# A change to a kernel

A Trainium2 kernel in Tile. Each change is traced through the code before it is run; then its result is given, and at the end why.

## The inputs

From the reference program:

~~~python
D_MODEL = 2048
BATCH = 1
SEQ = 256
DEPTH = 1
HEAD_DIM = 64
Q_CHUNK = 128
A_CONFIGS = ((128, 1), (512, 4), (2048, 16))
N_A_GROUPS = len(A_CONFIGS)
A_HEADS_PER_GROUP = 4
A_HEADS = N_A_GROUPS * A_HEADS_PER_GROUP
A_BLOCK = 128
B_HEADS = 8
MOBA_BLOCK = 256
MOBA_TOPK = 3
C_KV_HEADS = 3
C_GROUP = 4
C_HEADS = C_KV_HEADS * C_GROUP
CMP_STRIDE = 16
CMP_LEN = 2 * CMP_STRIDE
CMP_HIDDEN = 128
SLC_BLOCK = 64
SLC_TOPN = 16
WIN = 512
FORCE_SCORE = 1e9
N_HEADS = A_HEADS + B_HEADS + C_HEADS
MIX_WIDTH = N_HEADS * HEAD_DIM
A_WIDTH = 3 * A_HEADS * HEAD_DIM
B_WIDTH = 3 * B_HEADS * HEAD_DIM
C_Q_WIDTH = C_HEADS * HEAD_DIM
C_KV_WIDTH = 6 * C_KV_HEADS * HEAD_DIM
C_GATE_WIDTH = 3 * C_HEADS
IN_WIDTH = A_WIDTH + B_WIDTH + C_Q_WIDTH + C_KV_WIDTH + C_GATE_WIDTH
D_FF = 5632
CONV_WIDTH = 3
N_BUCKETS = 32
T5_MAX_DIST = 2048
EPS = 1e-6
NEG = -1e30
Q_SCALE = HEAD_DIM ** -0.5
kernel_name = "hybrid_dilated_moba_nsa_convffn"
_drawn_inputs = setup_inputs
def setup_inputs(seed: int = 0) -> dict:
    key = jax.random.key(seed)
    ks = jax.random.split(key, 14)
    nrm = jax.random.normal
    f32 = jnp.float32
    return {
        "x": nrm(ks[0], (BATCH, SEQ, D_MODEL), f32),
        "rel_table": 0.5 * nrm(ks[1], (N_HEADS, N_BUCKETS), f32),
        "w_in": nrm(ks[2], (DEPTH, D_MODEL, IN_WIDTH), f32) * D_MODEL ** -0.5,
        "w_out": nrm(ks[3], (DEPTH, MIX_WIDTH, D_MODEL), f32) * MIX_WIDTH ** -0.5,
        "cmp_w1": nrm(ks[4], (DEPTH, 2, CMP_LEN * HEAD_DIM, CMP_HIDDEN), f32) * (CMP_LEN * HEAD_DIM) ** -0.5,
        "cmp_w2": nrm(ks[5], (DEPTH, 2, CMP_HIDDEN, HEAD_DIM), f32) * CMP_HIDDEN ** -0.5,
        "cmp_pe": 0.5 * nrm(ks[6], (DEPTH, 2, CMP_LEN, HEAD_DIM), f32),
        "norm_attn": 1.0 + 0.05 * nrm(ks[7], (DEPTH, D_MODEL), f32),
        "norm_mlp": 1.0 + 0.05 * nrm(ks[8], (DEPTH, D_MODEL), f32),
        "w_up": nrm(ks[9], (DEPTH, D_MODEL, 2 * D_FF), f32) * D_MODEL ** -0.5,
        "conv_w": nrm(ks[10], (DEPTH, CONV_WIDTH, 2 * D_FF), f32) * CONV_WIDTH ** -0.5,
        "conv_b": 0.02 * nrm(ks[11], (DEPTH, 2 * D_FF), f32),
        "w_down": nrm(ks[12], (DEPTH, D_FF, D_MODEL), f32) * D_FF ** -0.5,
        "norm_final": 1.0 + 0.05 * nrm(ks[13], (D_MODEL,), f32),
    }
def setup_inputs(seed=0):
    import zlib
    import numpy as np
    out = dict(_drawn_inputs(seed))
    spreads = {}
    factors = {'norm_attn': 3.355, 'conv_b': 3.863, 'norm_mlp': 3.653}
    for name, (base, spread) in spreads.items():
        noise = np.random.default_rng([zlib.crc32(name.encode()), seed]).standard_normal(out[name].shape)
        drawn = base * np.exp(spread * noise) if base else spread * noise
        out[name] = __import__('jax').numpy.asarray(drawn.astype(out[name].dtype))
    for name, factor in factors.items():
        out[name] = (out[name] * factor).astype(out[name].dtype)
    return out
~~~

## The kernel

This version passes the check below. Parts that the changes do not touch are left out, as marked.

~~~python
import math
from contextlib import ExitStack
import numpy as np
import concourse.bass as bass
import concourse.tile as tile
from concourse import mybir
from concourse.masks import make_identity
from concourse._compat import with_exitstack
F32 = mybir.dt.float32
F32R = mybir.dt.float32r
AF = mybir.ActivationFunctionType
ALU = mybir.AluOpType
AX = mybir.AxisListType
P = 128
S = 256
D = 2048
NK = D // P
HD = 64
DFF = 5632
NF = DFF // P
EPS = 1e-6
BIG = 1e30
NB = 32
MAXD = 2048
NCMP = 15
NH = 2 * 17 + NCMP
CHUNK = 1024
RAW_BUFS, SPLIT_BUFS = 4, 5
NO = 14
TAIL = D - NO * P
KEPT = NK * 2 * S // TAIL
FULL_BUFS, KEY_BUFS, QUERY_BUFS, PTS_BUFS = 1, 9, 12, 6
GA = 768
OFF_B = 2304
OFF_C = 3840
OFF_KV = OFF_C + 768
OFF_G = OFF_KV + 1152
def _cols(start, n=HD):
    return list(range(start, start + n))
def _kv(i, kv):
    return _cols(OFF_KV + i * 192 + kv * HD)
def _plan():
    fm, names = [], {}
    def add(name, cols):
        assert len(cols) == P
        names[name] = len(fm)
        fm.append(cols)
    kvs = [(0, 0), (0, 1), (0, 2), (1, 0), (1, 1), (1, 2), (2, 0), (2, 1), (2, 2), (4, 0), (4, 1), (4, 2)]
    for u in range(6):
        add(f"ckv{u}", _kv(*kvs[2 * u]) + _kv(*kvs[2 * u + 1]))
    for p in range(6):
        add(f"cq{p}", _cols(OFF_C + p * P, P))
    for sp in range(2):
        for g in range(3):
            for j, c in enumerate("qk"):
                add(f"a{c}{g}{sp}", _cols(g * GA + j * 256 + sp * P, P))
    for p in range(4):
        for j, c in enumerate("qk"):
            add(f"b{c}{p}", _cols(OFF_B + j * 512 + p * P, P))
    tm = {
        "c": sum((_kv(3, kv) for kv in range(3)), []) + sum((_kv(5, kv) for kv in range(3)), []) + _cols(OFF_G, 36),
        "a0": sum((_cols(g * GA + 512, P) for g in range(3)), []),
        "a1": sum((_cols(g * GA + 512 + P, P) for g in range(3)), []),
        "b": _cols(OFF_B + 1024, 512),
    }
    return fm, names, tm
_FM, _NAMES, _TM = _plan()
_TMOFF = {}
_o = 0
for _k, _v in _TM.items():
    _TMOFF[_k] = _o
    _o += NK * len(_v)
_TMLEN = _o
@with_exitstack
def trunk(ctx, tc, xT, wfm, wtm, wout, wup, wdown, wlast, gT, w1, w2, pe, relT, convp, onehot, maskc, cmask, vbmask, out, out_t):
    nc = tc.nc
    V, A, T, G, DMA = nc.vector, nc.scalar, nc.tensor, nc.gpsimd, nc.sync.dma_start
    cp = ctx.enter_context(tc.tile_pool(name="const", bufs=1))
    wp = ctx.enter_context(tc.tile_pool(name="w", bufs=SPLIT_BUFS))
    mm = ctx.enter_context(tc.tile_pool(name="mm", bufs=3, space=bass.MemoryType.PSUM))
    dr = ctx.enter_context(tc.tile_pool(name="dr", bufs=1, space=bass.MemoryType.DRAM))
    ones = cp.tile([P, P], F32, name="ones")
    V.memset(ones, 1.0)
    ident = cp.tile([P, P], F32, name="ident")
    make_identity(nc, ident)
    GX = 3 * NK
    gx = cp.tile([P, GX + NK * S], F32, name="gx")
    gv = gx[:, :GX].rearrange("p (a k) -> p a k", a=3)
    x = gx[:, GX:].rearrange("p (k s) -> p k s", k=NK)
    warm = cp.tile([P, 1], F32, name="warm")
    def warm_sqrt(src):
        A.activation(warm, src, AF.Sqrt)
    warm_sqrt(ones[:, :1])
    idle = mm.tile([P, 512], F32, name="mm")
    for _ in range(6):
        T.matmul(idle[:, :P], ones, ones, start=True, stop=True)
    def split_w(src, n, before=None, raw=None, load=DMA):
        if before:
            before()
        raw = wp.tile([P, CHUNK], F32, name="raw", bufs=RAW_BUFS) if raw is None else raw()
        if src is not None:
            dst = raw[:, :n]
            load(dst if len(src.shape) == 2 else dst.rearrange("p (u c) -> p u c", u=src.shape[1]), src)
        wh = wp.tile([P, CHUNK], F32R, name="wh")
        A.copy(wh[:, :n], raw[:, :n])
        wl = wp.tile([P, CHUNK], F32R, name="wl")
        V.tensor_tensor(wl[:, :n], raw[:, :n], wh[:, :n].bitcast(F32), ALU.subtract)
        return wh, wl
    class Weights:
        def __init__(self, jobs, lead):
            self.jobs, self.at, self.lead, self.ready = jobs, 0, lead, []
        def get(self):
            while self.at < len(self.jobs) and len(self.ready) < self.lead:
                self.ready.append(split_w(*self.jobs[self.at]))
                self.at += 1
            return self.ready.pop(0)
    class Rms:
        def __init__(self, sums):
            self.ps = ps = mm.tile([P, 512], F32, name="mm")
            for tt in range(2):
                for i, q in enumerate(sums):
                    T.matmul(ps[:, tt:tt + 1], q[:, tt * P:(tt + 1) * P], ones[:, :1], start=i == 0, stop=i == len(sums) - 1)
            var = cp.tile([P, 2], F32, name="var")
            V.tensor_scalar(var, ps[:, :2], 1.0 / D, EPS, ALU.mult, ALU.add)
            r = self.r = cp.tile([P, 2], F32, name="rtok")
            A.activation(r, var, AF.Sqrt)
            V.reciprocal(r, r)
            t = cp.tile([P, 2], F32, name="rtmp")
            V.scalar_tensor_tensor(t, var, -0.5, r, ALU.mult, ALU.mult)
            V.tensor_mul(t, t, r)
            V.scalar_tensor_tensor(r, t, 1.5, r, ALU.add, ALU.mult)
        def spread(self, keep=True):
            ps = self.ps
            for tt in range(2):
                T.matmul(ps[:, S + tt * P:S + (tt + 1) * P], self.r[:, tt:tt + 1].to_broadcast([P, P]), ident, start=True, stop=True)
            if not keep:
                return ps[:, S:]
            rb = cp.tile([P, S], F32, name="rbc")
            V.tensor_copy(rb, ps[:, S:])
            return rb
    def split_x(gi, kts, xx):
        for kt in kts:
            A.activation(xx[:, kt, 0, :], x[:, kt, :], AF.Copy, scale=gv[:, gi, kt:kt + 1])
            V.scalar_tensor_tensor(xx[:, kt, 1, :], x[:, kt, :], gv[:, gi, kt:kt + 1], xx[:, kt, 0, :].bitcast(F32), ALU.mult, ALU.subtract)
    xx = cp.tile([P, NK, 2, S], F32R, name="xx")
    def product(ps, a, b, m, start, stop):
        def high():
            T.matmul(ps, a, m.rearrange("p c s -> p (c s)"), start=start, stop=stop)
        if start:
            high()
        T.matmul(ps[:, :S], b, m[:, 0, :], start=False, stop=False)
        if not start:
            high()
    def product_in_one(ps, a, b, m, start, stop):
        T.matmul(ps[:, :S], a, m[:, 0, :], start=start, stop=False)
        T.matmul(ps[:, :S], a, m[:, 1, :], start=False, stop=False)
        T.matmul(ps[:, :S], b, m[:, 0, :], start=False, stop=stop)
    def products(ps, w, n, kt0, m, start, stop, one=product):
        wh, wl = w
        for i in range(n):
            one(ps, wh[:, i * P:(i + 1) * P], wl[:, i * P:(i + 1) * P], m[:, kt0 + i], start and i == 0, stop and i == n - 1)
    def gather(pool, ps, bufs):
        t = pool.tile([P, S], F32, name="low", bufs=bufs)
        A.copy(t, ps[:, S:])
        V.tensor_tensor(t, ps[:, :S], t, ALU.add)
        return t
    with tc.tile_pool(name="sc", bufs=2, space=bass.MemoryType.PSUM) as scp, \
            tc.tile_pool(name="pt", bufs=2, space=bass.MemoryType.PSUM) as ptp, \
            tc.tile_pool(name="op", bufs=1, space=bass.MemoryType.PSUM) as opp, \
            tc.tile_pool(name="at", bufs=1) as ap, tc.tile_pool(name="rot", bufs=2) as rp:
        jobs = []
        def fm_jobs(name):
            u = _NAMES[name]
            for c in range(2):
                jobs.append((wfm[u, :, c * CHUNK:(c + 1) * CHUNK], CHUNK))
        def tm_jobs(name):
            n = 2 * len(_TM[name])
            for c in range(8):
                o = _TMOFF[name] + c * n
                jobs.append((wtm[:, o:o + n], n))
        order = [("t", "c")] + [("f", f"cq{p}") for p in range(6)]
        for sp in range(2):
            order += [("f", f"a{c}{g}{sp}") for g in range(3) for c in "qk"] + [("t", f"a{sp}")]
        order += [("f", f"b{c}{p}") for p in range(4) for c in "qk"]
        order.insert(len(order) - 8, ("t", "b"))
        ssq = cp.tile([P, S], F32, name="ssq2")
        acc = ap.tile([P, 4, S], F32, name="acc", tag="vb")
        def squares(a, b):
            if b <= 4:
                A.activation(acc[:, a:b, :], x[:, a:b, :], AF.Square)
                return
            for o in range(a, b, 2):
                sq = rp.tile([P, 2, S], F32, name="k", bufs=KEY_BUFS)
                A.activation(sq, x[:, o:o + 2, :], AF.Square)
                part = acc[:, o % 4:o % 4 + 2, :]
                V.tensor_tensor(part, part, sq, ALU.add)
        def x_load(*cuts):
            def go():
                for a, b in zip(cuts, cuts[1:]):
                    i, j = GX * (a > 0) + a * S, GX + b * S
                    DMA(gx[:, i:j], xT[:, i:j])
                    split_x(0, range(a, b), xx)
            return go
        blocks = [(0, 3, 0, 1, (0, 1)), (3, 3, 0, 1, None), (0, 3, 1, 1, (1, 2)), (3, 3, 1, 1, None), (0, 4, 2, 2, (2, 4)), (4, 2, 2, 2, None)]
        for g in range(1, 4):
            cuts = (4 * g, 4 * g + 4) if g == 1 else (4 * g, 4 * g + 2, 4 * g + 4)
            blocks += [(0, 2, 4 * g, 4, cuts), (2, 2, 4 * g, 4, None), (4, 2, 4 * g, 4, None)]
        for u, nu, kt, nk, cuts in blocks:
            src = wfm[u:u + nu, :, kt * P:(kt + nk) * P].rearrange("u p c -> p u c")
            jobs.append((src[:, 0, :] if nu == 1 else src, nu * nk * P, x_load(*cuts) if cuts else None)
                        + ((lambda: rp.tile([P, 384], F32, name="p", bufs=6), A.dma_start if (u, kt) == (0, 0) else DMA) if kt < 2 else ()))
        for kind, name in order:
            (fm_jobs if kind == "f" else tm_jobs)(name)
        for o in range(NK):
            jobs.append((wout[0, o, :, :768], 768))
            jobs.append((wout[0, o, :, 768:1536], 768))
        for o in range(0, NK, 2):
            jobs.append((wout[1, o // 2, :, :1024], 1024))
        wq = Weights(jobs, 3)
        st = {}
        def norm(n):
            st["rbc"] = n.spread()
            rt = st["rt"] = ap.tile([P, 2, 2], F32, name="rt2")
            V.tensor_copy(rt[:, :, 0], n.r)
            V.tensor_scalar_mul(rt[:, :, 1], n.r, -1.0)
        flip = ap.tile([P, P], F32, name="flip")
        relt = ap.tile([NB, NB], F32, name="relt")
        G.dma_start(relt, relT)
        oneh = rp.tile([NB, 384], F32, name="sb")
        G.dma_start(oneh, onehot)
        mc = rp.tile([NB, 384], F32, name="p", bufs=6)
        G.dma_start(mc, maskc)
        cm = ap.tile([P, 2, 2, 16], F32, name="cm")
        G.dma_start(cm, cmask)
        vbm = ap.tile([P, 4, 2], F32, name="vbm")
        G.dma_start(vbm, vbmask)
        pet = ap.tile([P, 2, 16], F32, name="pet")
        G.dma_start(pet, pe)
        w2t = ap.tile([P, 2, P], F32, name="w2t", tag="ob")
        G.dma_start(w2t, w2)
        table = dr.tile([NB, 384], F32, name="table")
        def biases():
            V.tensor_copy(flip, ident[:, ::-1])
            ps = opp.tile([P, 512], F32, name="o")
            T.matmul(ps[:NB, :384], relt, oneh, start=True, stop=True)
            rs = rp.tile([NB, 384], F32, name="p", bufs=6)
            V.scalar_tensor_tensor(rs, ps[:NB, :384], -1.0, mc, ALU.mult, ALU.add)
            G.dma_start(table, rs)
        def bias_tile(h):
            t = rp.tile([P, 2 * P], F32, name="bias", bufs=3)
            row = table[h:h + 1, 0:256]
            G.dma_start(t, bass.AP(tensor=row.tensor, offset=row.offset, ap=[[1, P], [1, 256]]))
            return t
        def half(i):
            return slice(64 * i, 64 * i + 64)
        def turned(t):
            return t.rearrange("p (b c) -> p b c", c=P)[:, :, ::-1]
        K2 = [ap.tile([P, 3, 272], F32, name=f"k2_{i}", tag=f"va{i}") for i in range(2)]
        qs, ks = {}, {}
        vt = {}
        def evac(name, ps):
            rbc = st["rbc"]
            full = gather(rp, ps, FULL_BUFS)
            if name[:3] == "ckv" and int(name[3]) < 3:
                u = int(name[3])
                for hf in range(2):
# ... lines 267 to 273 left out
            if name[1] == "q":
                for hf in range(2):
                    a, b = half(hf), half(1 - hf)
                    q = qs[name, hf] = rp.tile([P, S], F32R, name="q", bufs=QUERY_BUFS)
# ... lines 278 to 280 left out
                    V.scalar_tensor_tensor(to[1], src, -(HD ** -0.5), to[0].bitcast(F32), ALU.mult, ALU.subtract)
                return
            for hf in range(2):
                key = ("c",) + divmod(2 * (int(name[3]) - 3) + hf, 3) if name[0] == "c" else (name, hf)
                a, b = half(hf), half(1 - hf)
                k = ks[key] = rp.tile([P, 2, S], F32R, name="k", bufs=KEY_BUFS)
                A.copy(k[a, 0, :], full[a, :])
                A.copy(k[b, 0, :], full[a, :])
                V.tensor_tensor(k[a, 1, :], full[a, :], k[a, 0, :].bitcast(F32), ALU.subtract)
                A.copy(k[b, 1, :], k[a, 1, :].bitcast(F32))
        def clear():
            for t in K2:
                G.memset(t, 0.0)
        def fm_unit(name):
            ps = mm.tile([P, 512], F32, name="mm")
            for c in range(2):
                products(ps, wq.get(), 8, 8 * c, xx, c == 0, c == 1)
                yield
            evac(name, ps)
        def first_units():
            pss = [pool.tile([P, 512], F32, name=n) for pool, n in
                   ((mm, "mm"), (opp, "o"), (scp, "sc"), (scp, "sc"), (mm, "mm"), (ptp, "pt"))]
            for u, nu, kt, nk, _ in blocks:
                if (u, kt) == (0, 12):
                    clear()
                    squares(8, 12)
                    squares(12, 16)
                    V.tensor_tensor(acc[:, :2, :], acc[:, :2, :], acc[:, 2:, :], ALU.add)
                    V.tensor_tensor(ssq, acc[:, 0, :], acc[:, 1, :], ALU.add)
                    n = Rms([ssq])
                if u == 0 and kt in (4, 8):
                    for o in range(kt - 4, kt, 2):
                        squares(o, o + 2)
                w = wq.get()
                if u == 4 and kt > 2:
                    i = kt // 4 - 1
                    for j in ((0,), (1,), (2, 3))[i]:
                        DMA(w1t[:, j, :], w1[j // 2, :, j % 2 * 1024:j % 2 * 1024 + 1024])
                for j in range(nu):
                    products(pss[u + j], tuple(t[:, nk * P * j:nk * P * (j + 1)] for t in w), nk, kt, xx, kt == 0, kt == 12)
                    if kt == 12:
                        if u + j == 0:
                            norm(n)
                        evac(f"ckv{u + j}", pss[u + j])
        def tm_group(name):
            n = len(_TM[name])
            pss = [mm.tile([P, 512], F32, name="mm") for _ in range(2)]
            for c in range(8):
                wh, wl = wq.get()
                for i in range(2):
                    kt = 2 * c + i
                    a, b = wh[:, i * n:(i + 1) * n], wl[:, i * n:(i + 1) * n]
                    for tt in range(2):
                        ts = slice(tt * P, tt * P + P)
                        T.matmul(pss[tt][:, :n], xx[:, kt, 0, ts], a, start=kt == 0, stop=False)
                        T.matmul(pss[tt][:, :n], xx[:, kt, 1, ts], a, start=False, stop=False)
                        T.matmul(pss[tt][:, :n], xx[:, kt, 0, ts], b, start=False, stop=kt == NK - 1)
                yield
            nv = n - n % P
            v = vt[name] = ap.tile([P, 2, nv], F32, name=f"v_{name}", tag=f"v{name}")
            rt = st["rt"]
            if name == "c":
                ge = st["gate"] = ap.tile([P, 2, 36], F32, name="gate")
# ... lines 344 to 353 left out
        def compress():
            ups = ptp.tile([P, 512], F32, name="pt")
            for i in range(2):
                k2 = K2[i][:, :, 16:256].rearrange("p h (b l) -> p h b l", l=16)
                V.tensor_tensor(k2, k2, pet[:, i, :].unsqueeze(1).unsqueeze(1).to_broadcast([P, 3, 15, 16]), ALU.add)
            for l in range(16):
                for i in range(2):
                    T.matmul(ups[i * 64:i * 64 + NH, :P], K2[i].rearrange("p h c -> p (h c)")[:, 16 + l:16 + l + 16 * NH - 15:16],
                             w1t[:, 2 * i + l // 8, l % 8 * P:(l % 8 + 1) * P], start=l == 0, stop=l == 15)
            hs = rp.tile([P, P], F32, name="bias", bufs=3)
            G.memset(hs, 0.0)
            for i in range(2):
                A.copy(hs[i * 64:i * 64 + NH, :], ups[i * 64:i * 64 + NH, :P])
            yield
            hps = ptp.tile([P, 512], F32, name="pt")
            T.transpose(hps[:, :P], hs, ident)
            oo.append(ap.tile([P, 12, 2, S], F32R, name="oo", tag="oo"))
            hT = ap.tile([P, 2, 51], F32, name="hT")
            V.memset(hT, 0.0)
            hid = hT[:, :, :NH]
            A.copy(hid, hps[:, :P].rearrange("p (i n) -> p i n", i=2)[:, :, :NH])
            t = rp.tile([P, 2, NH], F32, name="p", bufs=6)
            V.tensor_mul(t, hid, hid)
            V.tensor_scalar(t, t, 0.044715, 1.0, ALU.mult, ALU.add)
            V.tensor_mul(t, t, hid)
            th = rp.tile([P, 2, NH], F32, name="pts", bufs=PTS_BUFS)
            A.activation(th, t, AF.Tanh, scale=math.sqrt(2.0 / math.pi))
            V.tensor_scalar(th, th, 0.5, 0.5, ALU.mult, ALU.add)
            V.tensor_mul(hid, th, hid)
            yield
            hr = ap.tile([P, 12, 16], F32, name="hr")
            V.memset(hr, 0.0)
            for h in range(3):
                V.tensor_copy(hr[:, 4 * h:4 * h + 4, :NCMP], hT[:, 1, 17 * h:17 * h + NCMP].unsqueeze(1).to_broadcast([P, 4, NCMP]))
            yield
            ps = ptp.tile([P, 512], F32, name="pt")
            T.matmul(ps[:, :51], w2t[:, 0, :], hT[:, 0, :], start=True, stop=True)
            T.matmul(ps[:, 128:256], hr[:, :8, :].rearrange("p h n -> p (h n)"), w2t[:, 1, :], start=True, stop=True)
            T.matmul(ps[:64, 256:384], hr[:, 8:, :].rearrange("p h n -> p (h n)"), w2t[:, 1, :], start=True, stop=True)
            kc = cmp["k"] = ap.tile([P, 3, 32], F32R, name="kc")
            src = ps[:, :51].rearrange("p (h n) -> p h n", n=17)[:, :, :16]
            A.copy(kc[:, :, :16], src)
            V.tensor_tensor(kc[:, :, 16:], src, kc[:, :, :16].bitcast(F32), ALU.subtract)
            big = cmp["big"] = ap.tile([P, 8, P], F32, name="cvals", tag="vb")
            vb = cmp["vb"] = [big[:, :4, :], big[:64, 4:6, :]]
            for j, (r, n) in enumerate(((P, 4), (64, 2))):
                src = ps[:r, 128 + 128 * j:256 + 128 * j].rearrange("p (c e) -> p c e", c=2)
                for p in range(n):
                    V.tensor_tensor(vb[j][:, p, :].rearrange("p (c e) -> p c e", c=2), src,
                                    vbm[:r, p, :].unsqueeze(2).to_broadcast([r, 2, HD]), ALU.mult)
            yield
        def cmp_attention():
            ge = st["gate"].rearrange("p t g -> p (t g)")
            ps = ptp.tile([P, 512], F32, name="pt")
            T.matmul(ps[:, :72], flip, ge, start=True, stop=True)
            V.tensor_copy(ge, ps[:, :72])
            sm = rp.tile([P, 2, 12, 16], F32, name="sb")
            for tt in range(2):
                sps = scp.tile([P, 512], F32, name="sc")
# ... lines 413 to 418 left out
            mn = ap.tile([P, 24], F32, name="cmn")
            V.tensor_reduce(mn, sm2, AX.X, ALU.min)
            V.tensor_tensor(sm2, sm2, mn.unsqueeze(2).to_broadcast([P, 24, 16]), ALU.subtract)
            e = rp.tile([P, 2, 12, 16], F32, name="p", bufs=6)
# ... lines 423 to 427 left out
            den = ap.tile([P, 24], F32, name="cden")
# ... lines 429 to 435 left out
            tp = ptp.tile([P, 512], F32, name="pt")
# ... lines 437 to 439 left out
            pc = cmp["pc"] = [cmp["big"][:, 6:8, :].rearrange("p a b -> p (a b)"), ap.tile([64, S], F32, name="pc1")]
# ... lines 441 to 444 left out
            def __init__(self, q, key, v, col, h, group, hf):
                self.q, self.key, self.v, self.col, self.h, self.group, self.hf = q, key, v, col, h, group, hf
        def scores(n):
            n.bias = st[n.h]
            n.s = scp.tile([P, 512], F32, name="sc")
            q = qs[n.q, n.hf]
            k = ks[n.key]
            T.matmul(n.s[:, :S], q[:, :P], k[:, :, :P], start=True, stop=True)
            for c in range(2):
                T.matmul(n.s[:, S:], q[:, P:], k[:, c, :], start=c == 0, stop=c == 1)
        def ahead(insts, j):
            for i in insts[j:j + 3]:
                if i.h not in st:
                    st[i.h] = bias_tile(i.h)
        def softmax(n):
            sb = rp.tile([P, 384], F32, name="sb")
            n.nm = rp.tile([P, 2], F32, name="nm", bufs=8)
            n.den = rp.tile([P, 2], F32, name="den", bufs=8)
            n.p = rp.tile([P, 384], F32, name="p", bufs=6)
# ... lines 464 to 467 left out
            if n.group != "a":
                n.f = rp.tile([P, 2], F32, name="f", bufs=8)
# ... lines 470 to 475 left out
        def mix(three):
            m = rp.tile([P, 2], F32, name="mixm")
            V.tensor_tensor(m, three[0].nm, three[1].nm, ALU.min)
            V.tensor_tensor(m, m, three[2].nm, ALU.min)
            w = rp.tile([P, 3, 2], F32, name="mixw")
# ... lines 481 to 483 left out
            s = rp.tile([P, 3, 2], F32, name="mixs")
            for g, n in enumerate(three):
                V.scalar_tensor_tensor(s[:, g, :], n.den, 1e-30, w[:, g, :], ALU.max, ALU.mult)
            t = rp.tile([P, 2], F32, name="mixt")
# ... lines 488 to 490 left out
            for g, n in enumerate(three):
                n.f = rp.tile([P, 2], F32, name="f", bufs=8)
                V.tensor_tensor(n.f, t, w[:, g, :], ALU.mult)
        def scale(n):
            V.tensor_scalar_mul(n.p[:, :P], n.p[:, :P], n.f[:, 0:1])
            V.tensor_scalar_mul(n.p[:, P:], n.p[:, P:], n.f[:, 1:2])
        def turn(n):
            n.t = ptp.tile([P, 512], F32, name="pt")
            T.transpose(n.t[:, :P], n.p[:, :P], ident)
            T.transpose(n.t[:, P:S], n.p[:, P:S], ident)
            T.transpose(n.t[:, S:384], n.p[:, S:384], ident)
            n.ts = rp.tile([P, 384], F32, name="pts", bufs=PTS_BUFS)
            A.copy(n.ts.rearrange("p (b c) -> p b c", c=P), turned(n.t[:, :384]))
        def values(heads):
            o = opp.tile([P, 512], F32, name="o")
            one = heads[0].group in "sw"
            if one:
                p = (heads[0].h - 20) // 2
                T.matmul(o[:, :S], cmp["vb"][p // 4][:, p % 4, :], cmp["pc"][p // 4], start=True, stop=False)
            lo, hi = slice(0, P), slice(P, S)
            for i in range(len(heads) - 2, -1, -2):
                if one:
                    at, parts = 0, ((1, hi, slice(S, 384), False, False), (0, slice(0, S), slice(0, S), False, i == 0))
                else:
                    at, parts = i // 2 * S, ((0, hi, hi, True, False), (1, hi, slice(S, 384), False, True), (0, lo, lo, True, True))
                for kt, cols, src, start, stop in parts:
                    for n in (heads[i + 1], heads[i]):
                        T.matmul(o[half(n.hf), at + cols.start:at + cols.stop], vt[n.v][:, kt, n.col:n.col + HD], n.ts[:, src], start=start, stop=stop)
            for i in range(0, len(heads), 2):
                if not one or i:
                    keep(heads[i].done, o[:, 0 if one else i // 2 * S:][:, :S])
        def keep(tile_i, o):
            if 6 <= tile_i < 10:
                t = ap.tile([P, 2, S], F32R, name=f"ob{tile_i}", tag=("vc", "va0", "va1", "ob")[tile_i - 6])
            else:
                t = oo[0][:, tile_i if tile_i < 6 else tile_i - 4]
            oparts[tile_i] = t
            A.copy(t[:, 0, :], o)
            V.tensor_tensor(t[:, 1, :], o, t[:, 0, :].bitcast(F32), ALU.subtract)
# ... lines 530 to 543 left out
        def c_attention():
            insts = []
            for p in range(6):
                kv = p // 2
                for br, (grp, base) in enumerate((("s", 0), ("w", 192))):
                    for hf in range(2):
                        i = Inst(f"cq{p}", ("c", br, kv), "c", base + kv * HD, 20 + 2 * p + hf, grp, hf)
                        i.done = 10 + p if grp == "w" else None
                        insts.append(i)
            yield from cmp_attention()
            yield from pipeline(insts, 2, lambda j: scale(insts[j]))
# ... lines 555 to 561 left out
            def after(j):
                if j >= 4:
                    three = insts[j - 4::2]
                    mix(three)
                    for i in three:
                        scale(i)
            yield from pipeline(insts, 6, after)
        def b_attention():
            insts = []
            for p in range(4):
                for hf in range(2):
                    i = Inst(f"bq{p}", (f"bk{p}", hf), "b", (2 * p + hf) * HD, 12 + 2 * p + hf, "b", hf)
                    i.done = 6 + p
                    insts.append(i)
            yield from pipeline(insts, 2, lambda j: scale(insts[j]))
        side = []
        def step():
            while side:
                try:
                    next(side[0])
                    return
                except StopIteration:
                    side.pop(0)
        def drain():
            while side:
                step()
        w1t = ap.tile([P, 4, 8 * P], F32, name="w1t", tag="oo")
        with tc.manual_schedule(engines={mybir.EngineType.SP}):
            first_units()
        biases()
        side.append(compress())
        ticks = 0
        for kind, name in order:
            unit = fm_unit(name) if kind == "f" else tm_group(name)
            for k, _ in enumerate(unit):
                if kind == "f" or k % 2 == 1:
                    ticks += 1
# ... lines 599 to 601 left out
            if name == "cq5":
                drain()
                side.append(c_attention())
            if name in ("a0", "a1"):
                side.append(a_attention(int(name[1])))
            if name == "bk3":
                side.append(b_attention())
        def add_to_x(o, ps, halves=2):
            for c in range(halves):
                V.tensor_tensor(x[:, o, :], ps[:, c * S:(c + 1) * S], x[:, o, :], ALU.add)
        first = [10, 11, 12, 13, 14, 15, 0, 1, 2, 3, 4, 5]
        for o in range(NK):
            ps = mm.tile([P, 512], F32, name="mm")
# ... lines 615 to 621 left out
        ssq2 = cp.tile([P, S], F32, name="ssq2")
        xx = cp.tile([P, NK, 2, S], F32R, name="xx")
        for o in range(NK):
            if o % 2 == 0:
                w = wq.get()
            ps = mm.tile([P, 512], F32, name="mm")
# ... lines 628 to 632 left out
            if o % 2 == 1:
                sq = rp.tile([P, 2, S], F32, name="k", bufs=KEY_BUFS)
# ... lines 635 to 640 left out
    jobs = []
# ... lines 642 to 648 left out
    kept = cp.tile([P, KEPT * TAIL], F32, name="xx")
    per = CHUNK // TAIL
    for c in [*range(0, NF, per), *range(0, KEPT, per)]:
        at = slice(c * TAIL, (c + per) * TAIL)
        jobs.append((None, CHUNK, None, lambda at=at: kept[:, at]) if c < KEPT else (wlast[:, at], CHUNK))
    wq = Weights(jobs, 3)
    with tc.tile_pool(name="act", bufs=1) as fp, tc.tile_pool(name="frot", bufs=2) as rp, \
            tc.tile_pool(name="up", bufs=5, space=bass.MemoryType.PSUM) as fps:
        cw = fp.tile([P, 2 * NF, 4], F32, name="cw")
        DMA(cw, convp)
        aa = fp.tile([P, NF, 2, S], F32R, name="aa")
        us = [fp.tile([P, 2 + S], F32, name=f"u{i}") for i in range(3)]
# ... lines 661 to 664 left out
        def conv(n, ps):
            u = us[n % 3]
            V.tensor_mul(u[:, 2:], gather(rp, ps, 1), rbc)
            acc = rp.tile([P, S], F32, name="acc", bufs=3)
# ... lines 669 to 680 left out
        for n in range(2 * NF):
            ps = fps.tile([P, 512], F32, name="up")
# ... lines 683 to 693 left out
        ssq3 = cp.tile([P, S], F32, name="ssq2")
        xt = [fp.tile([P, TAIL], F32, name=f"xt{h}", tag=f"u{h}") for h in range(2)]
        gt = fp.tile([P, TAIL], F32, name="gt", tag="u2")
        for o in range(NO):
            if o == 1:
                G.dma_start(gt, gT)
                ps = fps.tile([P, 512], F32, name="up")
# ... lines 701 to 707 left out
            ps = fps.tile([P, 512], F32, name="up")
# ... lines 709 to 712 left out
            sq = rp.tile([P, S], F32, name="sq", bufs=1)
# ... lines 714 to 720 left out
        part = fp.tile([P, 2], F32, name="part")
        chunks = list(range(0, NF, per))
        split = {}
        def finish(h, y):
            ts = slice(h * P, h * P + P)
            if h == 0:
                sums = mm.tile([P, 512], F32, name="mm")
# ... lines 728 to 731 left out
            sq = rp.tile([P, TAIL], F32, name="sq", bufs=1)
            var, r, t = (fp.tile([P, 1], F32, name=f"{n}{h}") for n in ("var", "r", "t"))
# ... lines 734 to 740 left out
            rb = mm.tile([P, 512], F32, name="mm")[:, :P]
# ... lines 742 to 745 left out
            for o, cuts in ((0, (0, 2, 5, 8)), (8, (8, 11, NO))):
                w = wp.tile([P, CHUNK], F32, name="raw", bufs=RAW_BUFS).rearrange("p (k s) -> p k s", s=P)
# ... lines 748 to 752 left out
        for h in range(2):
            ts = slice(h * P, h * P + P)
            ps = fps.tile([P, 512], F32, name="up")
# ... lines 756 to 771 left out
        for _ in ending:
            pass
def _buckets():
    n = np.arange(256)
    nf = np.maximum(n, 1).astype(np.float32)
    me = NB // 2
    large = me + (np.log(nf / np.float32(me)) / np.float32(math.log(MAXD / me)) * np.float32(NB - me)).astype(np.int32)
    return np.where(n < me, n, np.minimum(large, NB - 1))
def _constants():
    dist = 255 - np.arange(384)
    bucket = _buckets()[np.clip(dist, 0, 255)]
    onehot = (bucket[None, :] == np.arange(NB)[:, None]).astype(np.float32)
# ... lines 784 to 787 left out
    maskc = np.where(ok, 0.0, BIG).astype(np.float32)
    t = np.arange(256)
    n = np.arange(16)
    vis = (n[None, :] < NCMP) & (16 * n[None, :] + 31 <= t[:, None])
    cm = np.stack([np.where(vis, 0.0, BIG), np.where(vis, 1.0, 0.0)]).astype(np.float32)
    cm = np.ascontiguousarray(cm.reshape(2, 2, P, 16)[:, :, ::-1].transpose(2, 0, 1, 3))
    r = np.arange(P)[:, None, None]
    vbm = ((r // 32 == np.arange(4)[None, :, None]) & ((r % 32) // 16 == np.arange(2)[None, None, :])).astype(np.float32)
    return onehot, maskc, cm, vbm
def _tiles(w):
    k, n = w.shape
    return np.ascontiguousarray(w.reshape(k // P, P, n // P, P).transpose(2, 1, 0, 3).reshape(n // P, P, k))
def kernel(x, rel_table, w_in, w_out, cmp_w1, cmp_w2, cmp_pe, norm_attn, norm_mlp, w_up, conv_w, conv_b, w_down, norm_final):
    import concourse.bacc as _bacc
    from concourse.bass_utils import run_bass_kernel_spmd as _run
    x, rel_table, w_in, w_out, cmp_w1, cmp_w2, cmp_pe, norm_attn, norm_mlp, w_up, conv_w, conv_b, w_down, norm_final = (
        np.asarray(a) for a in (x, rel_table, w_in, w_out, cmp_w1, cmp_w2, cmp_pe, norm_attn, norm_mlp, w_up, conv_w, conv_b, w_down, norm_final))
    def feat(v):
        return np.moveaxis(v.reshape(v.shape[:-1] + (v.shape[-1] // P, P)), -1, 0)
    asc = np.ascontiguousarray
    wi = w_in[0].reshape(NK, P, -1)
    fm = np.concatenate([wi[:, :, c].transpose(1, 0, 2).reshape(1, P, D) for c in _FM])
    tm = np.concatenate([wi[:, :, c].transpose(1, 0, 2).reshape(P, -1) for c in _TM.values()], axis=1)
    wo = _tiles(w_out[0]).reshape(NK, P, NK, P)
    first = [10, 11, 12, 13, 14, 15, 0, 1, 2, 3, 4, 5]
    wo1 = asc(wo[:, :, first, :]).reshape(NK, P, 12 * P)
    wo2 = asc(wo[:, :, 6:10, :].reshape(NK // 2, 2, P, 4 * P).transpose(0, 2, 1, 3)).reshape(NK // 2, P, 8 * P)
    wu = _tiles(w_up[0])
    wu = asc(wu.reshape(2, NF, P, D).transpose(1, 0, 2, 3).reshape(2 * NF, P, D))
    cw = np.concatenate([conv_w[0], conv_b], axis=0)
    cw = feat(cw).reshape(P, 4, 2, NF).transpose(0, 3, 2, 1).reshape(P, 2 * NF, 4)
    w1 = cmp_w1[0].reshape(2, 2, 16, HD, P).transpose(0, 1, 3, 2, 4).reshape(2, P, 16 * P)
    pe = cmp_pe[0].reshape(2, 2, 16, HD).transpose(1, 3, 0, 2).reshape(P, 2, 16)
    w2 = np.concatenate([cmp_w2[0], cmp_w2[0]], axis=2).transpose(1, 0, 2)
    onehot, maskc, cm, vbm = _constants()
    ins = {
        "xT": np.concatenate([feat(np.stack([norm_attn[0], norm_mlp[0], norm_final])).reshape(P, 3 * NK),
                              feat(x[0]).transpose(0, 2, 1).reshape(P, NK * S)], axis=1),
        "wfm": fm, "wtm": tm, "wo1": wo1, "wo2": wo2, "wup": wu, "wdown": _tiles(w_down[0][:, :NO * P]),
        "wlast": w_down[0][:, NO * P:].reshape(NF, P, TAIL).transpose(1, 0, 2).reshape(P, NF * TAIL),
        "gT": np.repeat(norm_final[None, NO * P:], P, axis=0),
        "w1": w1, "w2": w2, "pe": pe, "relT": rel_table.T,
        "convp": cw, "onehot": onehot, "maskc": maskc, "cmask": cm, "vbmask": vbm,
    }
    nc = _bacc.Bacc("TRN2", target_bir_lowering=False, num_devices=1)
    arrays, args = {}, []
    for name, a in ins.items():
        a = asc(a)
        arrays[f"in_{name}_dram"] = a
        args.append(nc.dram_tensor(f"in_{name}_dram", a.shape, mybir.dt.from_np(a.dtype), kind="ExternalInput").ap())
    out = nc.dram_tensor("out_0_dram", (2, P, NO, P), F32, kind="ExternalOutput").ap()
    out_t = nc.dram_tensor("out_1_dram", (2, P, TAIL), F32, kind="ExternalOutput").ap()
    args[3:5] = [(args[3], args[4])]
    with tile.TileContext(nc, schedule_with_timeline_sim=True) as tc:
        trunk(tc, args[0], args[1], args[2], _Pair(*args[3]), *args[4:], out, out_t)
    r = _run(nc, [arrays], core_ids=[0])
    o, ot = r.results[0]["out_0_dram"], r.results[0]["out_1_dram"]
    return np.concatenate([o.transpose(0, 3, 2, 1).reshape(1, S, NO * P), ot.reshape(1, S, TAIL)], axis=2)
class _Pair:
    def __init__(self, a, b):
        self.p = (a, b)
    def __getitem__(self, i):
        return self.p[i[0]][i[1:]]
~~~

## The check

Each version is built for the chip and then run in the instruction-level simulator with its race detector on. The run must end, and the outputs must be finite and agree with the reference within bounds. A version can fail by a data race, a semaphore race, a deadlock, NaN or inf, wrong values, a read of memory that it has not written, or a refusal by the build. The simulator fills memory that was never written with NaN and refuses most reads of bytes that still belong to an earlier tile. Tile gives a tile its slot at its first write; tiles of one tag take their slots in the order in which the code first writes them, while other ready work may be reordered; a deadlock over slots is found when the kernel is built.

## Change 1, to the kernel above

~~~diff
--- before.py
+++ after.py
@@ -65,6 +65,13 @@
     }
     return fm, names, tm
 _FM, _NAMES, _TM = _plan()
+def _blocks():
+    r = [(0, 2, 0, 1, (0, 1)), (2, 4, 0, 1, None)] + [(0, 6, kt, 1, None) for kt in range(1, 8)]
+    for kt in (8, 12):
+        r += [(0, 2, kt, 4, (kt, kt + 2, kt + 4)), (2, 2, kt, 4, None), (4, 2, kt, 4, None)]
+    return r
+_BLOCKS = _blocks()
+BY_ONE = 9
 _TMOFF = {}
 _o = 0
 for _k, _v in _TM.items():
@@ -72,7 +79,7 @@
     _o += NK * len(_v)
 _TMLEN = _o
 @with_exitstack
-def trunk(ctx, tc, xT, wfm, wtm, wout, wup, wdown, wlast, gT, w1, w2, pe, relT, convp, onehot, maskc, cmask, vbmask, out, out_t):
+def trunk(ctx, tc, xT, wfirst, wfm, wtm, wout, wup, wdown, wlast, gT, w1, w2, pe, relT, convp, onehot, maskc, cmask, vbmask, out, out_t):
     nc = tc.nc
     V, A, T, G, DMA = nc.vector, nc.scalar, nc.tensor, nc.gpsimd, nc.sync.dma_start
     cp = ctx.enter_context(tc.tile_pool(name="const", bufs=1))
@@ -92,15 +99,17 @@
         A.activation(warm, src, AF.Sqrt)
     warm_sqrt(ones[:, :1])
     idle = mm.tile([P, 512], F32, name="mm")
-    for _ in range(6):
-        T.matmul(idle[:, :P], ones, ones, start=True, stop=True)
-    def split_w(src, n, before=None, raw=None, load=DMA):
+    full = cp.tile([P, P], F32R, name="full")
+    V.tensor_copy(full, ones)
+    for _ in range(5):
+        T.matmul(idle.rearrange("p (a c) -> p a c", c=P), full, full.unsqueeze(1).to_broadcast([P, 4, P]), start=True, stop=True)
+    def split_w(src, n, before=None, raw=None, kt=None):
         if before:
             before()
         raw = wp.tile([P, CHUNK], F32, name="raw", bufs=RAW_BUFS) if raw is None else raw()
         if src is not None:
             dst = raw[:, :n]
-            load(dst if len(src.shape) == 2 else dst.rearrange("p (u c) -> p u c", u=src.shape[1]), src)
+            DMA(dst if len(src.shape) == 2 else dst.rearrange("p (u c) -> p u c", u=src.shape[1]), src)
         wh = wp.tile([P, CHUNK], F32R, name="wh")
         A.copy(wh[:, :n], raw[:, :n])
         wl = wp.tile([P, CHUNK], F32R, name="wl")
@@ -138,10 +147,11 @@
             rb = cp.tile([P, S], F32, name="rbc")
             V.tensor_copy(rb, ps[:, S:])
             return rb
-    def split_x(gi, kts, xx):
-        for kt in kts:
-            A.activation(xx[:, kt, 0, :], x[:, kt, :], AF.Copy, scale=gv[:, gi, kt:kt + 1])
-            V.scalar_tensor_tensor(xx[:, kt, 1, :], x[:, kt, :], gv[:, gi, kt:kt + 1], xx[:, kt, 0, :].bitcast(F32), ALU.mult, ALU.subtract)
+    def split_x(gi, kts, xx, src=None):
+        for i, kt in enumerate(kts):
+            t = x[:, kt, :] if src is None else src[:, i, :]
+            A.activation(xx[:, kt, 0, :], t, AF.Copy, scale=gv[:, gi, kt:kt + 1])
+            V.scalar_tensor_tensor(xx[:, kt, 1, :], t, gv[:, gi, kt:kt + 1], xx[:, kt, 0, :].bitcast(F32), ALU.mult, ALU.subtract)
     xx = cp.tile([P, NK, 2, S], F32R, name="xx")
     def product(ps, a, b, m, start, stop):
         def high():
@@ -170,7 +180,7 @@
             tc.tile_pool(name="at", bufs=1) as ap, tc.tile_pool(name="rot", bufs=2) as rp:
         jobs = []
         def fm_jobs(name):
-            u = _NAMES[name]
+            u = _NAMES[name] - 6
             for c in range(2):
                 jobs.append((wfm[u, :, c * CHUNK:(c + 1) * CHUNK], CHUNK))
         def tm_jobs(name):
@@ -201,14 +211,12 @@
                     DMA(gx[:, i:j], xT[:, i:j])
                     split_x(0, range(a, b), xx)
             return go
-        blocks = [(0, 3, 0, 1, (0, 1)), (3, 3, 0, 1, None), (0, 3, 1, 1, (1, 2)), (3, 3, 1, 1, None), (0, 4, 2, 2, (2, 4)), (4, 2, 2, 2, None)]
-        for g in range(1, 4):
-            cuts = (4 * g, 4 * g + 4) if g == 1 else (4 * g, 4 * g + 2, 4 * g + 4)
-            blocks += [(0, 2, 4 * g, 4, cuts), (2, 2, 4 * g, 4, None), (4, 2, 4 * g, 4, None)]
-        for u, nu, kt, nk, cuts in blocks:
-            src = wfm[u:u + nu, :, kt * P:(kt + nk) * P].rearrange("u p c -> p u c")
-            jobs.append((src[:, 0, :] if nu == 1 else src, nu * nk * P, x_load(*cuts) if cuts else None)
-                        + ((lambda: rp.tile([P, 384], F32, name="p", bufs=6), A.dma_start if (u, kt) == (0, 0) else DMA) if kt < 2 else ()))
+        at = 0
+        for u, nu, kt, nk, cuts in _BLOCKS:
+            n = nu * nk * P + S * (nu == 6)
+            small = (lambda: rp.tile([P, 384], F32, name="p", bufs=6)) if nu * nk < 4 else None
+            jobs.append((wfirst[:, at:at + n], n, x_load(*cuts) if cuts else None, small, kt if nu == 6 else None))
+            at += n
         for kind, name in order:
             (fm_jobs if kind == "f" else tm_jobs)(name)
         for o in range(NK):
@@ -224,23 +232,18 @@
             V.tensor_copy(rt[:, :, 0], n.r)
             V.tensor_scalar_mul(rt[:, :, 1], n.r, -1.0)
         flip = ap.tile([P, P], F32, name="flip")
+        G.memset(flip, 0.0)
+        G.affine_select(out=flip, in_=flip, compare_op=ALU.not_equal, fill=1.0, base=1 - P, pattern=[[1, P]], channel_multiplier=1)
         relt = ap.tile([NB, NB], F32, name="relt")
-        G.dma_start(relt, relT)
         oneh = rp.tile([NB, 384], F32, name="sb")
-        G.dma_start(oneh, onehot)
         mc = rp.tile([NB, 384], F32, name="p", bufs=6)
-        G.dma_start(mc, maskc)
         cm = ap.tile([P, 2, 2, 16], F32, name="cm")
-        G.dma_start(cm, cmask)
         vbm = ap.tile([P, 4, 2], F32, name="vbm")
-        G.dma_start(vbm, vbmask)
         pet = ap.tile([P, 2, 16], F32, name="pet")
-        G.dma_start(pet, pe)
         w2t = ap.tile([P, 2, P], F32, name="w2t", tag="ob")
-        G.dma_start(w2t, w2)
         table = dr.tile([NB, 384], F32, name="table")
+        constants = {8: ((relt, relT), (oneh, onehot), (mc, maskc), (pet, pe)), 12: ((w2t, w2), (cm, cmask), (vbm, vbmask))}
         def biases():
-            V.tensor_copy(flip, ident[:, ::-1])
             ps = opp.tile([P, 512], F32, name="o")
             T.matmul(ps[:NB, :384], relt, oneh, start=True, stop=True)
             rs = rp.tile([NB, 384], F32, name="p", bufs=6)
@@ -300,24 +303,35 @@
         def first_units():
             pss = [pool.tile([P, 512], F32, name=n) for pool, n in
                    ((mm, "mm"), (opp, "o"), (scp, "sc"), (scp, "sc"), (mm, "mm"), (ptp, "pt"))]
-            for u, nu, kt, nk, _ in blocks:
+            for u, nu, kt, nk, _ in _BLOCKS[:BY_ONE]:
+                wh, wl = wq.get()
+                if kt % 2 == 0 and kt and u == 0:
+                    squares(kt - 2, kt)
+                for j in range(nu):
+                    T.matmul(pss[u + j], wh[:, j * P:(j + 1) * P], xx[:, kt].rearrange("p c s -> p (c s)"), start=kt == 0, stop=False)
+                for j in range(nu):
+                    T.matmul(pss[u + j][:, :S], wl[:, j * P:(j + 1) * P], xx[:, kt, 0, :], start=False, stop=False)
+            st["pss"] = pss
+        def rest_of_first():
+            pss = st["pss"]
+            for u, nu, kt, nk, _ in _BLOCKS[BY_ONE:]:
                 if (u, kt) == (0, 12):
                     clear()
-                    squares(8, 12)
                     squares(12, 16)
                     V.tensor_tensor(acc[:, :2, :], acc[:, :2, :], acc[:, 2:, :], ALU.add)
                     V.tensor_tensor(ssq, acc[:, 0, :], acc[:, 1, :], ALU.add)
                     n = Rms([ssq])
-                if u == 0 and kt in (4, 8):
-                    for o in range(kt - 4, kt, 2):
-                        squares(o, o + 2)
                 w = wq.get()
-                if u == 4 and kt > 2:
-                    i = kt // 4 - 1
-                    for j in ((0,), (1,), (2, 3))[i]:
+                if kt == 8:
+                    squares(6 + u, 8 + u)
+                if u == 2 and kt in constants:
+                    for c in constants[kt]:
+                        DMA(*c)
+                if u == 4:
+                    for j in ((0, 1), (2, 3))[kt // 4 - 2]:
                         DMA(w1t[:, j, :], w1[j // 2, :, j % 2 * 1024:j % 2 * 1024 + 1024])
                 for j in range(nu):
-                    products(pss[u + j], tuple(t[:, nk * P * j:nk * P * (j + 1)] for t in w), nk, kt, xx, kt == 0, kt == 12)
+                    products(pss[u + j], tuple(t[:, nk * P * j:nk * P * (j + 1)] for t in w), nk, kt, xx, False, kt == 12)
                     if kt == 12:
                         if u + j == 0:
                             norm(n)
@@ -369,7 +383,7 @@
             T.transpose(hps[:, :P], hs, ident)
             oo.append(ap.tile([P, 12, 2, S], F32R, name="oo", tag="oo"))
             hT = ap.tile([P, 2, 51], F32, name="hT")
-            V.memset(hT, 0.0)
+            G.memset(hT, 0.0)
             hid = hT[:, :, :NH]
             A.copy(hid, hps[:, :P].rearrange("p (i n) -> p i n", i=2)[:, :, :NH])
             t = rp.tile([P, 2, NH], F32, name="p", bufs=6)
@@ -382,7 +396,7 @@
             V.tensor_mul(hid, th, hid)
             yield
             hr = ap.tile([P, 12, 16], F32, name="hr")
-            V.memset(hr, 0.0)
+            G.memset(hr, 0.0)
             for h in range(3):
                 V.tensor_copy(hr[:, 4 * h:4 * h + 4, :NCMP], hT[:, 1, 17 * h:17 * h + NCMP].unsqueeze(1).to_broadcast([P, 4, NCMP]))
             yield
@@ -586,8 +600,11 @@
             while side:
                 step()
         w1t = ap.tile([P, 4, 8 * P], F32, name="w1t", tag="oo")
-        with tc.manual_schedule(engines={mybir.EngineType.SP}):
+        E = mybir.EngineType
+        with tc.manual_schedule(engines={E.SP, E.Activation, E.DVE, E.PE}):
             first_units()
+        with tc.manual_schedule(engines={E.SP}):
+            rest_of_first()
         biases()
         side.append(compress())
         ticks = 0
@@ -807,10 +824,16 @@
     asc = np.ascontiguousarray
     wi = w_in[0].reshape(NK, P, -1)
     fm = np.concatenate([wi[:, :, c].transpose(1, 0, 2).reshape(1, P, D) for c in _FM])
+    first = []
+    for u, nu, kt, nk, _ in _BLOCKS:
+        if nu == 6:
+            first.append(x[0, :, kt * P:(kt + 1) * P].T)
+        first.append(fm[u:u + nu, :, kt * P:(kt + nk) * P].transpose(1, 0, 2).reshape(P, -1))
+    first = np.concatenate(first, axis=1)
+    fm = fm[6:]
     tm = np.concatenate([wi[:, :, c].transpose(1, 0, 2).reshape(P, -1) for c in _TM.values()], axis=1)
     wo = _tiles(w_out[0]).reshape(NK, P, NK, P)
-    first = [10, 11, 12, 13, 14, 15, 0, 1, 2, 3, 4, 5]
-    wo1 = asc(wo[:, :, first, :]).reshape(NK, P, 12 * P)
+    wo1 = asc(wo[:, :, [10, 11, 12, 13, 14, 15, 0, 1, 2, 3, 4, 5], :]).reshape(NK, P, 12 * P)
     wo2 = asc(wo[:, :, 6:10, :].reshape(NK // 2, 2, P, 4 * P).transpose(0, 2, 1, 3)).reshape(NK // 2, P, 8 * P)
     wu = _tiles(w_up[0])
     wu = asc(wu.reshape(2, NF, P, D).transpose(1, 0, 2, 3).reshape(2 * NF, P, D))
@@ -823,7 +846,7 @@
     ins = {
         "xT": np.concatenate([feat(np.stack([norm_attn[0], norm_mlp[0], norm_final])).reshape(P, 3 * NK),
                               feat(x[0]).transpose(0, 2, 1).reshape(P, NK * S)], axis=1),
-        "wfm": fm, "wtm": tm, "wo1": wo1, "wo2": wo2, "wup": wu, "wdown": _tiles(w_down[0][:, :NO * P]),
+        "wfirst": first, "wfm": fm, "wtm": tm, "wo1": wo1, "wo2": wo2, "wup": wu, "wdown": _tiles(w_down[0][:, :NO * P]),
         "wlast": w_down[0][:, NO * P:].reshape(NF, P, TAIL).transpose(1, 0, 2).reshape(P, NF * TAIL),
         "gT": np.repeat(norm_final[None, NO * P:], P, axis=0),
         "w1": w1, "w2": w2, "pe": pe, "relT": rel_table.T,
@@ -837,9 +860,9 @@
         args.append(nc.dram_tensor(f"in_{name}_dram", a.shape, mybir.dt.from_np(a.dtype), kind="ExternalInput").ap())
     out = nc.dram_tensor("out_0_dram", (2, P, NO, P), F32, kind="ExternalOutput").ap()
     out_t = nc.dram_tensor("out_1_dram", (2, P, TAIL), F32, kind="ExternalOutput").ap()
-    args[3:5] = [(args[3], args[4])]
+    args[4:6] = [_Pair(args[4], args[5])]
     with tile.TileContext(nc, schedule_with_timeline_sim=True) as tc:
-        trunk(tc, args[0], args[1], args[2], _Pair(*args[3]), *args[4:], out, out_t)
+        trunk(tc, *args, out, out_t)
     r = _run(nc, [arrays], core_ids=[0])
     o, ot = r.results[0]["out_0_dram"], r.results[0]["out_1_dram"]
     return np.concatenate([o.transpose(0, 3, 2, 1).reshape(1, S, NO * P), ot.reshape(1, S, TAIL)], axis=2)
~~~

### Trace

**Step 1. The diff in order.**
- `_BLOCKS`, `BY_ONE = 9`: a new module-level block list replaces the local `blocks`.
- `trunk` takes a new DRAM operand `wfirst`.
- Warm-up: new tile `full` [128,128] F32R; five 512-column matmuls into `idle`.
- `split_w`: parameter `load` goes, `kt` arrives; the load is always `DMA`.
- `split_x`: an optional `src` argument.
- `fm_jobs`: index minus 6. The first jobs read slices of `wfirst` and carry `kt` as the fifth field.
- `flip` is made by `G.memset` and `affine_select`; constant loads move to SP at kt 8 and 12.
- `first_units` is cut in two; `rest_of_first` takes the blocks from 9 on.
- `hT`, `hr` memsets move to GpSimd.
- Four engines are scheduled manually around `first_units`.
- Host: `first` is packed, `fm = fm[6:]`, `_Pair` wraps args 4 and 5.

**Step 2. Block list.** `_blocks()` gives (0,2,0,1,(0,1)), (2,4,0,1,None), then (0,6,kt,1,None) for kt 1 to 7: nine entries, matching `BY_ONE = 9`. Six more follow, for kt 8 and 12. Products cover all six units for kt 0, for 1 to 7, and for 8 to 15. The count holds.

**Step 3. Operand order.** `ins` runs xT, wfirst, wfm, wtm, wo1, wo2, so args[4] and args[5] are wo1 and wo2, and `args[4:6] = [_Pair(...)]` leaves xT, wfirst, wfm, wtm, wout, wup, matching the new signature. `_Pair` is a module-level class, defined by the time `kernel` is called. Closed.

**Step 4. Warm-up.** `full` is written by `V.tensor_copy(full, ones)` before use. The moving view is [128,4,128], 512 columns, and `idle` is one 2 KiB bank, the limit the Trainium skill's PSUM page sets for one matmul output. Legal. The new tile costs 512 bytes a partition; no total can be formed from the printed lines.

**Step 5. Sizes of the first jobs.** Job 0: n = 2·128 = 256, `small` gives a 384-column tile. Job 1: 4·128 = 512 in `raw`. Jobs 2 to 8: 6·128 + 256 = 1024 = CHUNK. Jobs 9 to 14: 2·4·128 = 1024. All fit, and `at` advances by the same widths the host packs.

**Step 6. What the packed columns hold.** For nu == 6 the host does `first.append(x[0, :, kt * P:(kt + 1) * P].T)`, 256 columns of x, and then the 768 weight columns. So in jobs 2 to 8 raw[:, 0:256] is x for one kt and raw[:, 256:1024] the weights. Does the device take them apart? `split_w` receives `kt`, and its body is: `before()`, the raw tile, the `DMA`, `A.copy(wh[:, :n], raw[:, :n])`, and the `wl` subtraction over `:n`. `kt` is named in no line of that body. The hunk offsets (+7 before it, +9 after it) leave no room for another line there.

**Step 7. Consequence for the weights.** `first_units` reads `wh[:, j * P:(j + 1) * P]`. At kt = 1, j = 0 that is columns 0:128, which hold x for tokens 0 to 127 and not unit 0's weights; j = 2 begins unit 0's weights. All six units are displaced by two slots for seven kt values. This alone would make values wrong.

**Step 8. Who writes xx[:, 1]?** `xx` is written only by `split_x` up to this point. Its calls among the printed early lines are in `x_load`: `split_x(0, range(a, b), xx)`. Cuts are (0,1) at job 0, (8,10,12) at job 9, (12,14,16) at job 12. These write kt 0 and 8 to 15. `_BLOCKS` gives `None` for jobs 2 to 8, and the new `src` parameter of `split_x` is passed by no printed call. Nothing writes xx[:, 1] to xx[:, 7] before `first_units` reads them. The omitted lines near the end of the section belong to later stages and come after this read.

**Step 9. Run of the loop.** Trip 0 (u=0, kt=0) and trip 1 (u=2, kt=0) read xx[:, 0], which is written. Trip 2 has kt = 1: `T.matmul(pss[0], wh[:, 0:128], xx[:, 1]...)`, with 512 moving columns none of which were written. The `xx` tile is the first of its tag, so those bytes hold the fill. A middle trip (kt 4) and the last (kt 7) do the same.

**Step 10. The same hole in x.** `x_load` for (0,1) copies gx columns 0 to 48+256, that is x[:, 0]. The next loads begin at x[:, 8]. `squares(0, 2)`, called at kt = 2, reads x[:, 1, :], never loaded. `squares(2, 4)`, `(4, 6)` and `(6, 8)` likewise. So ACT meets unwritten bytes too.

**Step 11. Could the build stop earlier?** With four engines in program order, does a slot cycle arise? `lead` is 3, `raw` has 4 slots and wh/wl have 5 each; a new wh waits only on matmuls already written ahead of it, and raw only on the ACT copy and the DVE subtract of an earlier job. `mm` holds `idle`, pss[0] and pss[4]; the Rms tile then takes `idle`'s slot, whose users have finished. No cycle shows.

**Step 12. Remaining places.** `flip`: p + i − 127 = 0 is filled with 1.0, the antidiagonal that `ident[:, ::-1]` gave. GpSimd writes SBUF only, so its lack of PSUM access is not touched. PSUM groups: kt 0 starts each bank with a full 512-column matmul, later matmuls have start=False, and `rest_of_first` passes False, so the accumulation continues. `constants` land before `biases()` and `compress()` read them, with Tile tracking those edges. `wfm[u - 6]` matches `fm[6:]`. These hold.

**Step 13. Weighing.** The certain fault is the lost use of `kt`: x from the packed chunk never reaches `x` or `xx`. On every schedule the kt = 1 matmul reads SBUF bytes nobody wrote, ahead of any output comparison. The NaN fill would spread from there and the displaced weights would spoil values, but both follow that read or sit behind it. The forecast is a failure by a read of never-written memory, with NaN on the way as the nearest other name for it.

Verdict before the run: it reads memory that it has not written, or goes out of bounds (chance of passing: 2 in 100).

### Result

The version read memory that it had not written, or went out of bounds.

~~~text
RuntimeError: Attempt to read data for sbuf tensor xx_84 (id: 11) accessed memory that's uninitialized
~~~

## Trying a fix

Steps 6, 8 and 9 found it: `xx_84` in the message is the tile `xx`, whose entries kt 1 to 7 stay unwritten because `split_w` ignores `kt`; id 11 is the simulator's. The repair there also closes steps 7 and 10.

~~~diff
--- before.py
+++ after.py
@@ -111,8 +111,14 @@
             dst = raw[:, :n]
             DMA(dst if len(src.shape) == 2 else dst.rearrange("p (u c) -> p u c", u=src.shape[1]), src)
+        skip = 0
+        if kt is not None:
+            skip = S
+            V.tensor_copy(x[:, kt, :], raw[:, :S])
+            split_x(0, (kt,), xx, raw[:, :S].unsqueeze(1))
+        m = n - skip
         wh = wp.tile([P, CHUNK], F32R, name="wh")
-        A.copy(wh[:, :n], raw[:, :n])
+        A.copy(wh[:, :m], raw[:, skip:n])
         wl = wp.tile([P, CHUNK], F32R, name="wl")
-        V.tensor_tensor(wl[:, :n], raw[:, :n], wh[:, :n].bitcast(F32), ALU.subtract)
+        V.tensor_tensor(wl[:, :m], raw[:, skip:n], wh[:, :m].bitcast(F32), ALU.subtract)
         return wh, wl
     class Weights:
~~~

Jobs 2 to 8 now fill `x` and `xx` for kt 1 to 7 before their readers, and `wh` and `wl` receive the 768 weight columns from column 0. No tile is added. The copy and splits join the manual DVE and ACT orders after their load, so no slot cycle is expected. The remaining risk is a later fault that the early stop hid, in the moved constants or the left-out lines; it seems small. Chance of passing: 85 in 100.

The patched version passed the check.

The pass confirms that splitting the packed chunk inside `split_w` is enough under this check, though the patched version was not run on a chip. The patch cures the fault and keeps every line of the change's packing and scheduling. For each of jobs 2 to 8 it puts a copy and half of a split on the DVE, and the other half of the split on ACT, in their manual orders. No run tested the copy into `x`, the split into `xx` and the shift of the weights apart, so none is proven alone.

## Why change 1 failed

The deciding rule, that a version can fail by a read of memory that it has not written, is stated under the check and borne out by the message for this matmul's read of `xx`; the missing writer is shown by the code. Before change 1, the cuts given to `x_load` covered every kt, and each block held weights alone. A chip would be harmed too (not run): the code multiplies stale SBUF bytes and uses x as weights.

The trace in hindsight. Steps 6 and 8 decided it, and step 9 follows the reader to kt = 1; the message confirms the tensor.

Step 11 is false in "a new wh waits only on matmuls": the slot's earlier `wh` is also read by the DVE subtraction that makes `wl`, so that reader is waited on too. No cycle follows from it.

The displaced weights of step 7 and the unloaded x of step 10 are both mended in the patched version. The first result settles that no slot deadlock stops the build before the read, and the pass settles that the patched version has none.

To carry over. When a change moves the way a tile is filled, list for each loop index that is read the write that comes before the read. Where the move rests on a new parameter of a helper, as here for two operands packed into one DMA chunk, check that the helper's body uses it.
